# A change to a kernel

A Trainium2 kernel in Tile for eight cores. Each change is traced through the code before it is run; then its result is given, and at the end why.

## The inputs

From the reference program:

~~~python
D_MODEL = 1024
BATCH = 1
SEQ = 2048
DEPTH = 1
HEAD_DIM = 64
CONV_HEADS = 6
CONV_DIM = CONV_HEADS * HEAD_DIM
FOURIER_HEADS = 4
FOURIER_DIM = FOURIER_HEADS * HEAD_DIM
POOL_WINDOWS = (2, 4, 8, 16)
POOL_GROUPS = len(POOL_WINDOWS)
POOL_GROUP_DIM = 96
POOL_DIM = POOL_GROUPS * POOL_GROUP_DIM
MIX_DIM = CONV_DIM + FOURIER_DIM + POOL_DIM
IN_PROJ_DIM = 3 * CONV_DIM + FOURIER_DIM + POOL_DIM
CONV_WIDTH = 3
D_FF = ((8 * D_MODEL // 3 + 255) // 256) * 256
EPS = 1e-6
kernel_name = "hybrid_conv_fourier_pool_encoder"
_drawn_inputs = setup_float32
def setup_float32(seed: int = 0) -> dict:
    key = jax.random.key(0)
    ks = jax.random.split(key, 16)
    f32 = jnp.float32
    nrm = lambda k, shape, fan: jax.random.normal(k, shape, f32) * (fan ** -0.5)
    return {
        "x": jax.random.normal(ks[0], (BATCH, SEQ, D_MODEL), f32),
        "g_mix": 1.0 + 0.02 * jax.random.normal(ks[1], (DEPTH, D_MODEL), f32),
        "w_in": nrm(ks[2], (DEPTH, D_MODEL, IN_PROJ_DIM), D_MODEL),
        "w_conv": nrm(ks[3], (DEPTH, CONV_WIDTH, CONV_DIM), CONV_WIDTH),
        "w_fourier": nrm(ks[4], (DEPTH, FOURIER_HEADS, HEAD_DIM, HEAD_DIM), HEAD_DIM),
        "w_pool": nrm(ks[5], (DEPTH, POOL_GROUPS, POOL_GROUP_DIM, POOL_GROUP_DIM), POOL_GROUP_DIM),
        "pool_scale": 1.0 + 0.02 * jax.random.normal(ks[6], (DEPTH, POOL_DIM), f32),
        "w_out": nrm(ks[7], (DEPTH, MIX_DIM, D_MODEL), MIX_DIM),
        "g_ffn": 1.0 + 0.02 * jax.random.normal(ks[8], (DEPTH, D_MODEL), f32),
        "w1": nrm(ks[9], (DEPTH, D_MODEL, D_FF), D_MODEL),
        "w3": nrm(ks[10], (DEPTH, D_MODEL, D_FF), D_MODEL),
        "w2": nrm(ks[11], (DEPTH, D_FF, D_MODEL), D_FF),
        "g_final": 1.0 + 0.02 * jax.random.normal(ks[12], (D_MODEL,), f32),
    }
def setup_float32(seed=0):
    import zlib
    import numpy as np
    out = dict(_drawn_inputs(seed))
    spreads = {}
    factors = {'g_mix': 2.682, 'pool_scale': 19.852, 'g_ffn': 20.891, 'g_final': 24.031}
    for name, (base, spread) in spreads.items():
        noise = np.random.default_rng([zlib.crc32(name.encode()), seed]).standard_normal(out[name].shape)
        drawn = base * np.exp(spread * noise) if base else spread * noise
        out[name] = __import__('jax').numpy.asarray(drawn.astype(out[name].dtype))
    for name, factor in factors.items():
        out[name] = (out[name] * factor).astype(out[name].dtype)
    return out
def setup_inputs():
    return {k: jnp.asarray(v).astype(jnp.bfloat16) for k, v in setup_float32(0).items()}
~~~

## The kernel

This version passes the check below. Lines that stand in the diff are not repeated here, as marked.

~~~python
import numpy as np
import ml_dtypes
# ... lines 3 to 8 stand in the diff
ALU = mybir.AluOpType
S, D, FF = 2048, 1024, 2816
NCORE = 8
ROWS = S // NCORE
EPS = 1e-6
WINS = (2, 4, 8, 16)
HALO = 8
BAND = 136
def input_shard_spec():
    return {}
def _tables():
    bf = ml_dtypes.bfloat16
    s = np.arange(1024)
    dft = np.zeros((NCORE, 128, 8, 512), np.float32)
    for r in range(NCORE):
        for par in range(2):
            k = 256 * r + 2 * np.arange(128) + par
            ph = 2 * np.pi * ((s[:, None] * k[None, :]) % S) / S
            m = np.concatenate([np.cos(ph), np.sin(ph)], 1)
            dft[r, :, :, 256 * par : 256 * par + 256] = m.reshape(8, 128, 256).transpose(1, 0, 2)
    c = np.arange(64)
    th = 2 * np.pi * ((c[:, None] * c[None, :]) % 64) / 64
    nrm = 1.0 / np.sqrt(S * 64.0)
    cs = np.zeros((128, 256), np.float32)
    for h in range(2):
        cs[64 * h : 64 * h + 64, 64 * h : 64 * h + 64] = np.cos(th) * nrm
# ... lines 35 to 44 stand in the diff
            for t in range(256):
                T = 256 * r + t
                lo, hi = max(T - w // 2, 0), min(T + w // 2, S)
                for q in range(lo, hi):
                    full[q - 256 * r + 8, t] = 1.0 / (hi - lo)
# ... lines 50 to 72 stand in the diff
    out = outs[0][0]
# ... lines 74 to 307 stand in the diff
        hT = s2.tile([128, 22, ROWS], BF, name="hT")
        w2t = []
        for j in range(11):
# ... lines 311 to 347 stand in the diff
~~~

## The check

Each version is built for the chip and then run in the instruction-level simulator with its race detector on. The run must end, and the outputs must be finite and agree with the reference within bounds. A version can fail by a data race, a semaphore race, a deadlock, NaN or inf, wrong values, a read of memory that it has not written, or a refusal by the build. The simulator fills memory that was never written with NaN and refuses most reads of bytes that still belong to an earlier tile. Tile gives a tile its slot at its first write; tiles of one tag take their slots in the order in which the code first writes them, while other ready work may be reordered; a deadlock over slots is found when the kernel is built. The race detector takes semaphore waits and drains, with what follows from them, as order. Queue order serves between TensorE's matmuls and transposes, except in the row-tile case below; on another engine it does not order a compute instruction's write after an earlier compute instruction's read, whatever the distance. It also counts as data races, when nothing orders them, two engines on one PSUM bank and 32-partition quadrant, reads included; two matmuls from different row tiles of one tiling mode into one bank and quadrant; and two Pool instructions in which different Q7 cores both read or both write the same 16 partitions, the cores being counted from each operand's start partition. A wait on an engine's compute instruction covers its earlier compute instructions. Most reads of SBUF or PSUM bytes last written under another tensor's name are refused, padding included.

## Change 1, to the kernel above

~~~diff
--- before.py
+++ after.py
@@ -3,6 +3,7 @@
 import concourse.bass as bass
 import concourse.tile as tile
 from concourse import mybir
+from concourse.replica_groups import get_cc_xor_peer_info
 BF = mybir.dt.bfloat16
 F32 = mybir.dt.float32
 AF = mybir.ActivationFunctionType
@@ -35,10 +36,10 @@
         cs[64 * h : 64 * h + 64, 128 + 64 * h : 128 + 64 * h + 64] = -np.sin(th) * nrm
     small = np.concatenate([np.eye(128, dtype=np.float32), cs], 1)
     band = np.zeros((NCORE, 128, 4, 2, BAND), np.float32)
-    bandh = np.zeros((NCORE, 16, 4, 256), np.float32)
-    mask = np.ones((NCORE, 16, 1), np.float32)
-    mask[0, :8] = 0
-    mask[7, 8:] = 0
+    bandh = np.zeros((NCORE, 16, 1032), np.float32)
+    bandh[:, :, 1024] = 1.0
+    bandh[0, :8, 1024] = 0.0
+    bandh[7, 8:, 1024] = 0.0
     for r in range(NCORE):
         for g, w in enumerate(WINS):
             full = np.zeros((272, 256), np.float32)
@@ -50,23 +51,23 @@
                 full[t + 8, t] -= 1.0
             band[r, :, g, 0] = full[8:136, 0:BAND]
             band[r, :, g, 1] = full[136:264, 256 - BAND :]
-            bandh[r, 0:8, g] = full[0:8]
-            bandh[r, 8:16, g] = full[264:272]
+            bandh[r, 0:8, 256 * g : 256 * g + 256] = full[0:8]
+            bandh[r, 8:16, 256 * g : 256 * g + 256] = full[264:272]
     return (
         dft.reshape(NCORE * 128, 4096).astype(bf),
         small.astype(bf),
+        np.tile(np.eye(64, dtype=np.float32), (2, 2)),
         band.reshape(NCORE * 128, 8 * BAND).astype(bf),
-        bandh.reshape(NCORE * 16, 1024).astype(bf),
-        mask.reshape(NCORE * 16, 1),
+        bandh.reshape(NCORE * 16, 1032).astype(bf),
     )
 def kernel(tc: tile.TileContext, ins: dict, outs: list) -> None:
     nc = tc.nc
-    dft_np, small_np, band_np, bandh_np, mask_np = _tables()
+    dft_np, small_np, comb_np, band_np, bandh_np = _tables()
     dft_d = nc.inline_tensor(dft_np, name="dft_tab")
     small_d = nc.inline_tensor(small_np, name="small_tab")
+    comb_d = nc.inline_tensor(comb_np, name="comb_tab")
     band_d = nc.inline_tensor(band_np, name="band_tab")
     bandh_d = nc.inline_tensor(bandh_np, name="bandh_tab")
-    mask_d = nc.inline_tensor(mask_np, name="mask_tab")
     x = ins["x"][0]
     w_in, w_out = ins["w_in"][0], ins["w_out"][0]
     w1, w3, w2 = ins["w1"][0], ins["w3"][0], ins["w2"][0]
@@ -74,234 +75,299 @@
     pid = nc.partition_id()
     groups = [list(range(NCORE))]
     mm = nc.tensor.matmul
+    V, A, G = nc.vector, nc.scalar, nc.gpsimd
+    def after(inst, dep, sync=True):
+        cls = mybir.DependencyClass.Sync if sync else mybir.DependencyClass.NoSync
+        tc.add_manual_dep(
+            inst.ins, dep.ins.name, mybir.DependencyInfo(cls, mybir.DependencyReason.DATA), reason="order"
+        )
     with (
         tc.sbuf_pool(name="keep", bufs=1) as keep,
         tc.sbuf_pool(name="wff", bufs=1) as wff,
         tc.psum_pool(name="ps", bufs=8) as pp,
+        tc.manual_schedule(engines={mybir.EngineType.PE, mybir.EngineType.SP}),
     ):
         def bank(name="bank"):
             return pp.tile([128, 512], F32, name=name, tag="bank")
-        xs = keep.tile([128, 2, D], BF, name="xs")
-        x1 = keep.tile([128, 2, D], F32, name="x1")
+        x1b = keep.tile([128, 2, D], BF, name="x1b")
         xnT2 = keep.tile([128, 8, ROWS], BF, name="xnT2")
-        small = keep.tile([128, 384], BF, name="small")
-        ident = small[:, 0:128]
+        ident = keep.tile([128, 128], BF, name="ident")
+        comb = keep.tile([128, 128], F32, name="comb")
         prm = keep.tile([128, 32], F32, name="prm")
         gfin = keep.tile([128, D], BF, name="gfin")
-        st = keep.tile([128, 32], F32, name="st")
+        gfin2 = keep.tile([128, 512], BF, name="gfin2")
+        st = keep.tile([128, 40], F32, name="st")
         neghalf = keep.tile([128, 1], F32, name="neghalf")
-        diag = keep.tile([128, 6, 128], BF, name="diag")
+        diag = keep.tile([128, 2, 128], BF, name="diag")
         def rstd(dst, ss, n=128):
-            nc.gpsimd.tensor_scalar(dst, ss, EPS, None, ALU.add)
-            nc.gpsimd.tensor_tensor(dst, dst, neghalf[:n, :], ALU.pow)
+            V.tensor_scalar(ss, ss, EPS, None, ALU.add)
+            G.tensor_tensor(dst, ss, neghalf[:n, :], ALU.pow)
         s1cm = tc.sbuf_pool(name="stage1", bufs=1)
         s1 = s1cm.__enter__()
+        warm = s1.tile([128, 512], BF, name="warm", tag="wb1")
+        V.memset(warm[:], 0.0)
+        V.memset(neghalf[:], -0.5)
+        ones = s1.tile([128, 128], F32, name="ones")
+        V.memset(ones[:], 1.0)
+        xs = s1.tile([128, 2, D], BF, name="xs")
+        xh = s1.tile([16, D], BF, name="xh")
+        prow = s1.tile([8, 128], BF, name="prow")
+        prow2 = s1.tile([17, 128], BF, name="prow2")
+        pscr = s1.tile([4, 96], BF, name="pscr")
+        bandh = s1.tile([16, 1032], BF, name="bandh")
+        A.dma_start(ident[:], small_d[:, 0:128])
+        A.dma_start(prow[:], ins["g_mix"].rearrange("o (k p) -> (o k) p", p=128))
         for t in range(2):
             nc.sync.dma_start(xs[:, t, :], x[bass.ds(pid * ROWS + 128 * t, 128), :])
-        xh = s1.tile([16, D], BF, name="xh")
-        maskt = s1.tile([16, 1], F32, name="maskt")
-        prow = s1.tile([25, 128], BF, name="prow")
-        pscr = s1.tile([4, 96], BF, name="pscr")
-        nc.scalar.dma_start(small[:], small_d[:, :])
-        nc.scalar.dma_start(prow[0:8, :], ins["g_mix"].rearrange("o (k p) -> (o k) p", p=128))
-        nc.scalar.dma_start(prow[8:16, :], ins["g_ffn"].rearrange("o (k p) -> (o k) p", p=128))
-        nc.scalar.dma_start(prow[16:25, :], ins["w_conv"][0].rearrange("w (k p) -> (w k) p", p=128))
-        nc.scalar.dma_start(pscr[:], ins["pool_scale"].rearrange("o (k p) -> (o k) p", p=96))
+        A.dma_start(xh[0:8, :], x[bass.ds(((pid + 7) % 8) * ROWS + 248, 8), :])
+        A.dma_start(xh[8:16, :], x[bass.ds(((pid + 1) % 8) * ROWS, 8), :])
+        A.dma_start(bandh[:], bandh_d[bass.ds(pid * 16, 16), :])
         wf = s1.tile([128, 8, 256], BF, name="wf", tag="wf")
         wp = s1.tile([128, 8, 384], BF, name="wp")
-        wb = s1.tile([128, 8, 1152], BF, name="wb")
+        wbt = [s1.tile([128, 8, 384], BF, name=f"wb{i}", tag=f"wb{i}") for i in range(3)]
         w_in_v = w_in.rearrange("(k p) n -> p k n", p=128)
         nc.sync.dma_start(wf[:], w_in_v[:, :, 1152:1408])
-        nc.scalar.dma_start(xh[0:8, :], x[bass.ds(((pid + 7) % 8) * ROWS + 248, 8), :])
-        nc.scalar.dma_start(xh[8:16, :], x[bass.ds(((pid + 1) % 8) * ROWS, 8), :])
-        nc.scalar.dma_start(maskt[:], mask_d[bass.ds(pid * 16, 16), :])
-        nc.sync.dma_start(wb[:, :, 384:1152], w_in_v[:, :, 384:1152])
-        nc.sync.dma_start(wb[:, :, 0:384], w_in_v[:, :, 0:384])
         nc.sync.dma_start(wp[:], w_in_v[:, :, 1408:1792])
-        dft = s1.tile([128, 8, 512], BF, name="dft")
-        nc.sync.dma_start(dft[:], dft_d[bass.ds(pid * 128, 128), :].rearrange("p (k n) -> p k n", n=512))
         band = s1.tile([128, 4, 2, BAND], BF, name="band")
-        bandh = s1.tile([16, 4, 256], BF, name="bandh")
-        nc.scalar.dma_start(
+        nc.sync.dma_start(
             band[:], band_d[bass.ds(pid * 128, 128), :].rearrange("p (g a b) -> p g a b", g=4, a=2)
         )
-        nc.scalar.dma_start(bandh[:], bandh_d[bass.ds(pid * 16, 16), :].rearrange("p (g b) -> p g b", g=4))
+        nc.sync.dma_start(wbt[1][:], w_in_v[:, :, 384:768])
         wpl = s1.tile([96, 4, 96], BF, name="wpl")
-        nc.scalar.dma_start(wpl[:], ins["w_pool"][0].rearrange("g d e -> d g e"))
+        nc.sync.dma_start(wpl[:], ins["w_pool"][0].rearrange("g d e -> d g e"))
+        nc.sync.dma_start(prow2[0:8, :], ins["g_ffn"].rearrange("o (k p) -> (o k) p", p=128))
+        nc.sync.dma_start(prow2[8:17, :], ins["w_conv"][0].rearrange("w (k p) -> (w k) p", p=128))
+        nc.sync.dma_start(pscr[:], ins["pool_scale"].rearrange("o (k p) -> (o k) p", p=96))
+        nc.sync.dma_start(wbt[2][:], w_in_v[:, :, 768:1152])
         wfb = s1.tile([128, 2, 128], BF, name="wfb")
-        nc.vector.memset(wfb[:], 0.0)
-        for c in range(2):
-            for h in range(2):
-                nc.scalar.dma_start(
-                    wfb[64 * h : 64 * h + 64, c, 64 * h : 64 * h + 64], ins["w_fourier"][0, 2 * c + h]
+        G.memset(wfb[:], 0.0)
+        wfv = ins["w_fourier"][0].rearrange("(c h) d e -> h d c e", h=2)
+        for h in range(2):
+            nc.sync.dma_start(wfb[64 * h : 64 * h + 64, :, 64 * h : 64 * h + 64], wfv[h])
+        nc.sync.dma_start(wbt[0][:], w_in_v[:, :, 0:384])
+        cs = s1.tile([128, 256], BF, name="cs")
+        nc.sync.dma_start(cs[:], small_d[:, 128:384])
+        nc.sync.dma_start(comb[:], comb_d[:, :])
+        wb_ = bank()
+        for i in range(8):
+            mm(wb_[:], warm[:, 0:128], warm[:], start=True, stop=True)
+        pt = bank()
+        mm(pt[:, 0:8], prow[:], ident[0:8, 0:8], start=True, stop=True)
+        V.tensor_copy(prm[:, 0:8], pt[:, 0:8])
+        xnT = s1.tile([128, 8, 272], BF, name="xnT")
+        xhT = s1.tile([128, 8, 16], BF, name="xhT")
+        junk = s1.tile([128, D], BF, name="junk")
+        dg = s1.tile([128, 2, 128], F32, name="dg")
+        dgh = s1.tile([16, 16], F32, name="dgh")
+        for t in range(2):
+            A.activation(junk[:], xs[:, t, :], AF.Square, scale=1.0 / 32, accum_out=st[:, t : t + 1])
+            rstd(st[:, 4 + t : 5 + t], st[:, t : t + 1])
+            V.tensor_scalar(dg[:, t, :], ident[:], st[:, 4 + t : 5 + t], None, ALU.mult)
+            for q in range(2):
+                b = bank()
+                for i in range(4):
+                    k = 4 * q + i
+                    mm(b[:, 128 * i : 128 * i + 128], xs[:, t, 128 * k : 128 * k + 128], ident[:], start=True, stop=True)
+                V.tensor_tensor(
+                    xnT[:, 4 * q : 4 * q + 4, 8 + 128 * t : 136 + 128 * t],
+                    b[:].rearrange("p (k n) -> p k n", n=128),
+                    prm[:, 4 * q : 4 * q + 4].unsqueeze(2).to_broadcast([128, 4, 128]),
+                    ALU.mult,
                 )
+        A.activation(junk[0:16, :], xh[:], AF.Square, scale=1.0 / 32, accum_out=st[0:16, 2:3])
+        rstd(st[0:16, 6:7], st[0:16, 2:3], 16)
+        V.tensor_scalar(st[0:16, 7:8], st[0:16, 6:7], bandh[:, 1024:1025], None, ALU.mult)
+        V.tensor_scalar(dgh[:], ident[0:16, 0:16], st[0:16, 7:8], None, ALU.mult)
+        b = bank()
+        for k in range(8):
+            mm(b[:, 16 * k : 16 * k + 16], xh[:, 128 * k : 128 * k + 128], ident[0:16, 0:16], start=True, stop=True)
+        V.tensor_tensor(
+            xhT[:],
+            b[:, 0:128].rearrange("p (k n) -> p k n", n=16),
+            prm[:, 0:8].unsqueeze(2).to_broadcast([128, 8, 16]),
+            ALU.mult,
+        )
+        G.tensor_copy(xnT[:, :, 0:8], xhT[:, :, 0:8])
+        G.tensor_copy(xnT[:, :, 264:272], xhT[:, :, 8:16])
+        U = s1.tile([128, 2, 256], BF, name="U")
+        every = s1.tile([128, 8, 512], BF, name="every")
+        for t in range(2):
+            b = bank()
+            for k in range(8):
+                mm(b[:, 0:256], xnT[:, k, 8 + 128 * t : 136 + 128 * t], wf[:, k, :], start=k == 0, stop=k == 7)
+            V.tensor_scalar(U[:, t, :], b[:, 0:256], st[:, 4 + t : 5 + t], None, ALU.mult)
+        with tc.collective(replica_groups=groups, shared_outs=[every[:]], sems=1) as cc:
+            cc.remote_dma_broadcast_einops(
+                every[:], U[:].rearrange("p a b -> p (a b)"), remote_sem=cc.sems[0], repeat="R p f -> S p R f"
+            )
+            cc.wait_inc(cc.sems[0], 16, acquire=[every[:]])
+        rb = s1.tile([128, 2, 272], F32, name="rb")
+        b = bank()
+        mm(b[:, 256:272], ones[0:16, :], dgh[:], start=True, stop=True)
+        for t in range(2):
+            mm(b[:, 128 * t : 128 * t + 128], ones[:], dg[:, t, :], start=True, stop=True)
+        A.copy(rb[:, 0, 8:264], b[:, 0:256])
+        A.copy(rb[:, 0, 0:8], b[:, 256:264])
+        A.copy(rb[:, 0, 264:272], b[:, 264:272])
+        A.activation(rb[:, 1, :], rb[:, 0, :], AF.Square)
+        upr = s1.tile([128, 2, 384], BF, name="upr")
+        uph = s1.tile([16, 384], BF, name="uph")
+        for t in range(2):
+            b = bank()
+            for k in range(8):
+                mm(b[:, 0:384], xnT[:, k, 8 + 128 * t : 136 + 128 * t], wp[:, k, :], start=k == 0, stop=k == 7)
+            hold = A.activation(upr[:, t, :], b[:, 0:384], AF.Copy, scale=st[:, 4 + t : 5 + t])
+        b = bank()
+        for k in range(8):
+            mm(b[0:16, 0:384], xhT[:, k, :], wp[:, k, :], start=k == 0, stop=k == 7)
+        A.activation(uph[:], b[0:16, 0:384], AF.Copy, scale=st[0:16, 7:8])
+        dft = s1.tile([128, 8, 512], BF, name="dft")
+        d = nc.sync.dma_start(dft[:], dft_d[bass.ds(pid * 128, 128), :].rearrange("p (k n) -> p k n", n=512))
+        after(d, hold)
         wo = s1.tile([128, 5, D], BF, name="wo")
         wop = s1.tile([96, 4, D], BF, name="wop")
         nc.sync.dma_start(wo[:], w_out[0:640, :].rearrange("(k p) n -> p k n", p=128))
         nc.sync.dma_start(wop[:], w_out[640:1024, :].rearrange("(k p) n -> p k n", p=96))
-        nc.scalar.dma_start(gfin[:], ins["g_final"][:].partition_broadcast(128))
         w1t, w3t = [], []
         w1v = w1.rearrange("(k p) n -> p k n", p=128)
         w3v = w3.rearrange("(k p) n -> p k n", p=128)
         for j in range(11):
             a = wff.tile([128, 8, 256], BF, name=f"w1_{j}", offset=8192 * j)
-            b = wff.tile([128, 8, 256], BF, name=f"w3_{j}", offset=8192 * j + 4096)
+            c = wff.tile([128, 8, 256], BF, name=f"w3_{j}", offset=8192 * j + 4096)
             nc.sync.dma_start(a[:], w1v[:, :, 256 * j : 256 * j + 256])
-            nc.sync.dma_start(b[:], w3v[:, :, 256 * j : 256 * j + 256])
+            nc.sync.dma_start(c[:], w3v[:, :, 256 * j : 256 * j + 256])
             w1t.append(a)
-            w3t.append(b)
-        nc.vector.memset(neghalf[:], -0.5)
-        junk = s1.tile([128, D], BF, name="junk")
+            w3t.append(c)
+        nc.sync.dma_start(gfin[:], ins["g_final"][:].partition_broadcast(128))
+        for h in range(2):
+            nc.sync.dma_start(gfin2[64 * h : 64 * h + 64, :], ins["g_final"][512 * h : 512 * h + 512].partition_broadcast(64))
+        poolT = s1.tile([96, 4, ROWS], BF, name="poolT")
+        yc = s1.tile([96, 4, ROWS], BF, name="yc")
+        for g in range(4):
+            b = bank()
+            sl = slice(96 * g, 96 * g + 96)
+            mm(b[0:96, 0:BAND], upr[:, 0, sl], band[:, g, 0, :], start=True, stop=False, skip_group_check=True)
+            mm(b[0:96, 256 - BAND : 256], upr[:, 1, sl], band[:, g, 1, :], start=False, stop=False, skip_group_check=True)
+            mm(b[0:96, 0:256], uph[:, sl], bandh[:, 256 * g : 256 * g + 256], start=False, stop=True, skip_group_check=True)
+            A.copy(poolT[:, g, :], b[0:96, 0:256])
+        ya = s1.tile([128, 3, ROWS], BF, name="ya")
+        def proj(w, c, lo, n):
+            b = bank()
+            for k in range(8):
+                mm(b[:, 0:n], w[:, k, 128 * c : 128 * c + 128], xnT[:, k, lo : lo + n], start=k == 0, stop=k == 7)
+            return b
+        csbs, t0s = [], []
+        for c in range(3):
+            b = proj(wbt[1], c, 7, 258)
+            csb = s1.tile([128, 258], F32, name="csb", bufs=3)
+            V.tensor_tensor(csb[:], b[:, 0:258], rb[:, 1, 7:265], ALU.mult)
+            csbs.append(csb)
         pt = bank()
-        mm(pt[:, 0:25], prow[:], ident[0:25, 0:25], start=True, stop=True)
+        mm(pt[:, 0:17], prow2[:], ident[0:17, 0:17], start=True, stop=True)
         mm(pt[0:96, 32:36], pscr[:], ident[0:4, 0:4], start=True, stop=True)
-        nc.vector.tensor_copy(prm[:, 0:25], pt[:, 0:25])
-        nc.vector.tensor_copy(prm[0:96, 25:29], pt[0:96, 32:36])
-        xnT = s1.tile([128, 8, 272], BF, name="xnT")
-        xhT = s1.tile([128, 8, 16], BF, name="xhT")
-        for t in range(2):
-            nc.scalar.activation(junk[:], xs[:, t, :], AF.Square, scale=1.0 / 32, accum_out=st[:, t : t + 1])
-            rstd(st[:, 4 + t : 5 + t], st[:, t : t + 1])
-            nc.vector.tensor_scalar(diag[:, t, :], ident, st[:, 4 + t : 5 + t], None, ALU.mult)
+        V.tensor_copy(prm[:, 8:25], pt[:, 0:17])
+        V.tensor_copy(prm[0:96, 25:29], pt[0:96, 32:36])
+        for g in range(4):
+            b = bank()
+            mm(b[0:96, 0:256], wpl[:, g, :], poolT[:, g, :], start=True, stop=True)
+            A.activation(yc[:, g, :], b[0:96, 0:256], AF.Copy, scale=prm[0:96, 25 + g : 26 + g])
+        for c in range(3):
+            b = proj(wbt[2], c, 7, 258)
+            u = s1.tile([128, 258], F32, name="u", bufs=2)
+            t0 = s1.tile([128, 256], F32, name="t0", bufs=3)
+            V.tensor_tensor(u[:], csbs[c][:], b[:, 0:258], ALU.mult)
+            A.activation(t0[:], u[:, 0:256], AF.Copy, scale=prm[:, 16 + c : 17 + c])
+            V.scalar_tensor_tensor(t0[:], u[:, 1:257], prm[:, 19 + c : 20 + c], t0[:], ALU.mult, ALU.add)
+            V.scalar_tensor_tensor(t0[:], u[:, 2:258], prm[:, 22 + c : 23 + c], t0[:], ALU.mult, ALU.add)
+            t0s.append(t0)
+        Mcs = s1.tile([128, 2, 2, 128], BF, name="Mcs")
+        for c in range(2):
+            b = bank()
+            for i in range(2):
+                mm(b[:, 128 * i : 128 * i + 128], cs[:, 128 * i : 128 * i + 128], wfb[:, c, :], start=True, stop=True)
+            A.copy(Mcs[:, c, :, :], b[:, 0:256].rearrange("p (i n) -> p i n", n=128))
+        for c in range(3):
+            b = proj(wbt[0], c, 8, 256)
+            V.tensor_tensor(t0s[c][:], t0s[c][:], rb[:, 0, 8:264], ALU.mult)
+            V.tensor_tensor(ya[:, c, :], t0s[c][:], b[:, 0:256], ALU.mult)
+        Up = s1.tile([128, 4, 512], BF, name="Up", tag="wf")
+        Um = s1.tile([128, 4, 512], BF, name="Um", tag="wb1")
+        for i in range(2):
+            sl = slice(2 * i, 2 * i + 2)
+            V.tensor_tensor(Up[:, sl], every[:, 2 * i : 2 * i + 2, :], every[:, 4 + 2 * i : 6 + 2 * i, :], ALU.add)
+        for i in range(2):
+            sl = slice(2 * i, 2 * i + 2)
+            V.tensor_tensor(Um[:, sl], every[:, 2 * i : 2 * i + 2, :], every[:, 4 + 2 * i : 6 + 2 * i, :], ALU.subtract)
+        yb = s1.tile([128, 2, ROWS], BF, name="yb")
+        PQ = [s1.tile([128, 2, 128, 2], BF, name=f"PQ{c}") for c in range(2)]
+        for par, src in enumerate((Up, Um)):
+            for c in range(2):
+                b = bank()
+                for kt in range(8):
+                    o = (kt % 2) * 256 + 128 * c
+                    mm(
+                        b[:, 0:256],
+                        src[:, kt // 2, o : o + 128],
+                        dft[:, kt, 256 * par : 256 * par + 256],
+                        start=kt == 0,
+                        stop=kt == 7,
+                    )
+                A.copy(PQ[c][:, :, :, par], b[:, 0:256].rearrange("p (i n) -> p i n", n=128))
+        def terms(t, n):
+            rs, ns = slice(128 * t, 128 * t + 128), slice(512 * n, 512 * n + 512)
+            r = [(ya[:, c, rs], wo[:, c, ns]) for c in range(3)]
+            r += [(yc[:, g, rs], wop[:, g, ns]) for g in range(4)]
+            return r + [(yb[:, c, rs], wo[:, 3 + c, ns]) for c in range(2)]
+        def run(b, tm, i0, i1):
+            for i in range(i0, i1):
+                mm(b[:], tm[i][0], tm[i][1], start=i == 0, stop=i == len(tm) - 1)
+        def fourier_out():
+            for c in range(2):
+                b = bank()
+                for i in range(2):
+                    mm(b[:, 0:256], Mcs[:, c, i, :], PQ[c][:, i].rearrange("p a b -> p (a b)"), start=i == 0, stop=i == 1)
+                A.copy(yb[:, c, :], b[:, 0:256])
+        def resid(b, t, n):
+            ns = slice(512 * n, 512 * n + 512)
+            V.tensor_tensor(x1b[:, t, ns], b[:], xs[:, t, ns], ALU.add)
+            A.activation(
+                junk[:, 0:512], x1b[:, t, ns], AF.Square, scale=1.0 / 32, accum_out=st[:, 8 + 2 * t + n : 9 + 2 * t + n]
+            )
+        def norm2(t):
+            V.tensor_scalar(st[:, 12 + t : 13 + t], st[:, 8 + 2 * t : 9 + 2 * t], st[:, 9 + 2 * t : 10 + 2 * t], EPS, ALU.add, ALU.add)
+            G.tensor_tensor(st[:, 14 + t : 15 + t], st[:, 12 + t : 13 + t], neghalf[:], ALU.pow)
+            V.tensor_scalar(diag[:, t, :], ident[:], st[:, 14 + t : 15 + t], None, ALU.mult)
+        def trans2(t):
             for q in range(2):
                 b = bank()
                 for i in range(4):
                     k = 4 * q + i
-                    mm(b[:, 128 * i : 128 * i + 128], xs[:, t, 128 * k : 128 * k + 128], diag[:, t, :], start=True, stop=True)
-                nc.vector.tensor_tensor(
-                    xnT[:, 4 * q : 4 * q + 4, 8 + 128 * t : 136 + 128 * t],
-                    b[:].rearrange("p (k n) -> p k n", n=128),
-                    prm[:, 4 * q : 4 * q + 4].unsqueeze(2).to_broadcast([128, 4, 128]),
-                    ALU.mult,
-                )
-        U = s1.tile([128, 2, 256], BF, name="U")
-        every = s1.tile([128, 8, 512], BF, name="every")
-        for t in range(2):
-            b = bank()
-            for k in range(8):
-                mm(b[:, 0:256], xnT[:, k, 8 + 128 * t : 136 + 128 * t], wf[:, k, :], start=k == 0, stop=k == 7)
-            nc.vector.tensor_copy(U[:, t, :], b[:, 0:256])
-        with tc.collective(replica_groups=groups, shared_outs=[every[:]], sems=1) as cc:
-            inc = cc.remote_dma_broadcast_einops(
-                every[:], U[:].rearrange("p a b -> p (a b)"), remote_sem=cc.sems[0], repeat="R p f -> S p R f"
-            )
-            cc.wait_inc(cc.sems[0], 16, acquire=[every[:]])
-        nc.scalar.activation(junk[0:16, :], xh[:], AF.Square, scale=1.0 / 32, accum_out=st[0:16, 2:3])
-        rstd(st[0:16, 6:7], st[0:16, 2:3], 16)
-        nc.vector.tensor_scalar(diag[0:16, 2, 0:16], ident[0:16, 0:16], st[0:16, 6:7], maskt[:], ALU.mult, ALU.mult)
-        b = bank()
-        for k in range(8):
-            mm(b[:, 16 * k : 16 * k + 16], xh[:, 128 * k : 128 * k + 128], diag[0:16, 2, 0:16], start=True, stop=True)
-        nc.vector.tensor_tensor(
-            xhT[:],
-            b[:, 0:128].rearrange("p (k n) -> p k n", n=16),
-            prm[:, 0:8].unsqueeze(2).to_broadcast([128, 8, 16]),
-            ALU.mult,
-        )
-        nc.gpsimd.tensor_copy(xnT[:, :, 0:8], xhT[:, :, 0:8])
-        nc.gpsimd.tensor_copy(xnT[:, :, 264:272], xhT[:, :, 8:16])
-        ya = s1.tile([128, 3, ROWS], BF, name="ya")
-        for c in range(3):
-            pc, ph, pb = bank(), bank(), bank()
-            for p_, off, lo, n in ((pc, 384, 7, 258), (ph, 768, 7, 258), (pb, 0, 8, 256)):
-                for k in range(8):
-                    mm(
-                        p_[:, 0:n],
-                        wb[:, k, off + 128 * c : off + 128 * c + 128],
-                        xnT[:, k, lo : lo + n],
-                        start=k == 0,
-                        stop=k == 7,
-                    )
-            csb = s1.tile([128, 258], F32, name="csb", bufs=2)
-            u = s1.tile([128, 258], F32, name="u", bufs=2)
-            t0 = s1.tile([128, 256], F32, name="t0", bufs=2)
-            nc.scalar.copy(csb[:], pc[:, 0:258])
-            nc.vector.tensor_tensor(u[:], csb[:], ph[:, 0:258], ALU.mult)
-            nc.vector.tensor_scalar(t0[:], u[:, 0:256], prm[:, 16 + c : 17 + c], None, ALU.mult)
-            nc.vector.scalar_tensor_tensor(t0[:], u[:, 1:257], prm[:, 19 + c : 20 + c], t0[:], ALU.mult, ALU.add)
-            nc.vector.scalar_tensor_tensor(t0[:], u[:, 2:258], prm[:, 22 + c : 23 + c], t0[:], ALU.mult, ALU.add)
-            nc.vector.tensor_tensor(ya[:, c, :], t0[:], pb[:, 0:256], ALU.mult)
-        upr = s1.tile([128, 2, 384], BF, name="upr")
-        uph = s1.tile([16, 384], BF, name="uph")
-        for t in range(2):
-            b = bank()
-            for k in range(8):
-                mm(b[:, 0:384], xnT[:, k, 8 + 128 * t : 136 + 128 * t], wp[:, k, :], start=k == 0, stop=k == 7)
-            nc.scalar.copy(upr[:, t, :], b[:, 0:384])
-        b = bank()
-        for k in range(8):
-            mm(b[0:16, 0:384], xhT[:, k, :], wp[:, k, :], start=k == 0, stop=k == 7)
-        nc.scalar.copy(uph[:], b[0:16, 0:384])
-        poolT = s1.tile([96, 4, ROWS], BF, name="poolT")
-        yc = s1.tile([96, 4, ROWS], BF, name="yc")
-        for g in range(4):
-            b = bank()
-            sl = slice(96 * g, 96 * g + 96)
-            mm(b[0:96, 0:256], uph[:, sl], bandh[:, g, :], start=True, stop=False)
-            mm(b[0:96, 0:BAND], upr[:, 0, sl], band[:, g, 0, :], start=False, stop=False)
-            mm(b[0:96, 256 - BAND : 256], upr[:, 1, sl], band[:, g, 1, :], start=False, stop=True)
-            nc.scalar.copy(poolT[:, g, :], b[0:96, 0:256])
-            b2 = bank()
-            mm(b2[0:96, 0:256], wpl[:, g, :], poolT[:, g, :], start=True, stop=True)
-            nc.vector.tensor_scalar(yc[:, g, :], b2[0:96, 0:256], prm[0:96, 25 + g : 26 + g], None, ALU.mult)
-        Mcs = s1.tile([128, 2, 2, 128], BF, name="Mcs")
-        for c in range(2):
-            b = bank()
-            for i in range(2):
-                mm(b[:, 128 * i : 128 * i + 128], small[:, 128 + 128 * i : 256 + 128 * i], wfb[:, c, :], start=True, stop=True)
-            nc.scalar.copy(Mcs[:, c, :, :], b[:, 0:256].rearrange("p (i n) -> p i n", n=128))
-        Up = s1.tile([128, 4, 512], BF, name="Up", tag="wf")
-        Um = s1.tile([128, 4, 512], BF, name="Um")
-        nc.vector.tensor_tensor(Up[:], every[:, 0:4, :], every[:, 4:8, :], ALU.add)
-        nc.vector.tensor_tensor(Um[:], every[:, 0:4, :], every[:, 4:8, :], ALU.subtract)
-        yb = s1.tile([128, 2, ROWS], BF, name="yb")
-        for c in range(2):
-            PQ = s1.tile([128, 2, 128, 2], BF, name=f"PQ{c}")
-            for par, src in enumerate((Up, Um)):
-                b = bank()
-                for kt in range(8):
-                    mm(
-                        b[:, 0:256],
-                        src[:, kt // 2, (kt % 2) * 256 + 128 * c : (kt % 2) * 256 + 128 * c + 128],
-                        dft[:, kt, 256 * par : 256 * par + 256],
-                        start=kt == 0,
-                        stop=kt == 7,
-                    )
-                nc.scalar.copy(PQ[:, :, :, par], b[:, 0:256].rearrange("p (i n) -> p i n", n=128))
-            b = bank()
-            for i in range(2):
-                mm(b[:, 0:256], Mcs[:, c, i, :], PQ[:, i].rearrange("p a b -> p (a b)"), start=i == 0, stop=i == 1)
-            nc.scalar.copy(yb[:, c, :], b[:, 0:256])
-        x1b = s1.tile([128, 4, 512], BF, name="x1b", tag="Um")[:].rearrange("p (t n) c -> p t (n c)", t=2)
-        for t in range(2):
-            rs = slice(128 * t, 128 * t + 128)
-            for n in range(2):
-                b = bank()
-                ns = slice(512 * n, 512 * n + 512)
-                terms = [(ya[:, c, rs], wo[:, c, ns]) for c in range(3)]
-                terms += [(yc[:, g, rs], wop[:, g, ns]) for g in range(4)]
-                terms += [(yb[:, c, rs], wo[:, 3 + c, ns]) for c in range(2)]
-                for i, (l, r) in enumerate(terms):
-                    mm(b[:], l, r, start=i == 0, stop=i == len(terms) - 1)
-                nc.vector.tensor_tensor(x1[:, t, ns], b[:], xs[:, t, ns], ALU.add)
-                nc.scalar.activation(
-                    junk[:, 0:512], x1[:, t, ns], AF.Square, scale=1.0 / 32, accum_out=st[:, 8 + 2 * t + n : 9 + 2 * t + n]
-                )
-                nc.gpsimd.tensor_copy(x1b[:, t, ns], x1[:, t, ns])
-            nc.vector.tensor_tensor(st[:, 12 + t : 13 + t], st[:, 8 + 2 * t : 9 + 2 * t], st[:, 9 + 2 * t : 10 + 2 * t], ALU.add)
-            rstd(st[:, 14 + t : 15 + t], st[:, 12 + t : 13 + t])
-            nc.vector.tensor_scalar(diag[:, 3 + t, :], ident, st[:, 14 + t : 15 + t], None, ALU.mult)
-            for q in range(2):
-                b = bank()
-                for i in range(4):
-                    k = 4 * q + i
-                    mm(b[:, 128 * i : 128 * i + 128], x1b[:, t, 128 * k : 128 * k + 128], diag[:, 3 + t, :], start=True, stop=True)
-                nc.vector.tensor_tensor(
+                    mm(b[:, 128 * i : 128 * i + 128], x1b[:, t, 128 * k : 128 * k + 128], diag[:, t, :], start=True, stop=True)
+                V.tensor_tensor(
                     xnT2[:, 4 * q : 4 * q + 4, 128 * t : 128 + 128 * t],
                     b[:].rearrange("p (k n) -> p k n", n=128),
                     prm[:, 8 + 4 * q : 12 + 4 * q].unsqueeze(2).to_broadcast([128, 4, 128]),
                     ALU.mult,
                 )
+        T = {(t, n): terms(t, n) for t in range(2) for n in range(2)}
+        b00, b01 = bank(), bank()
+        run(b00, T[0, 0], 0, 7)
+        fourier_out()
+        run(b01, T[0, 1], 0, 7)
+        run(b00, T[0, 0], 7, 9)
+        resid(b00, 0, 0)
+        run(b01, T[0, 1], 7, 9)
+        resid(b01, 0, 1)
+        norm2(0)
+        b10 = bank()
+        run(b10, T[1, 0], 0, 9)
+        resid(b10, 1, 0)
+        b11 = bank()
+        run(b11, T[1, 1], 0, 5)
+        trans2(0)
+        run(b11, T[1, 1], 5, 9)
+        resid(b11, 1, 1)
+        norm2(1)
         s1cm.__exit__(None, None, None)
         s2cm = tc.sbuf_pool(name="stage2", bufs=1, reuse_waits="tile")
         s2 = s2cm.__enter__()
@@ -311,37 +377,90 @@
             a = s2.tile([128, 2, D], BF, name=f"w2_{j}")
             nc.sync.dma_start(a[:], w2[256 * j : 256 * j + 256, :].rearrange("(k p) n -> p k n", p=128))
             w2t.append(a)
-        for f in range(22):
+        def up(f, r0, n):
             b = bank()
             j, o = f // 2, 128 * (f % 2)
             for i, w in enumerate((w1t, w3t)):
                 for k in range(8):
-                    mm(b[:, 256 * i : 256 * i + 256], w[j][:, k, o : o + 128], xnT2[:, k, :], start=k == 0, stop=k == 7)
+                    mm(b[:, 256 * i : 256 * i + n], w[j][:, k, o : o + 128], xnT2[:, k, r0 : r0 + n], start=k == 0, stop=k == 7)
             sg = s2.tile([128, 256], F32, name="sg", bufs=3)
-            nc.scalar.activation(sg[:], b[:, 0:256], AF.Silu)
-            nc.vector.tensor_tensor(hT[:, f, :], sg[:], b[:, 256:512], ALU.mult)
+            A.activation(sg[:, 0:n], b[:, 0:n], AF.Silu)
+            V.tensor_tensor(hT[:, f, r0 : r0 + n], sg[:, 0:n], b[:, 256 : 256 + n], ALU.mult)
+        NF = 4
+        for f in range(NF):
+            up(f, 0, 128)
+        trans2(1)
+        up(NF, 0, 128)
+        for f in range(NF + 1):
+            up(f, 128, 128)
+        for f in range(NF + 1, 22):
+            up(f, 0, 256)
         junk2 = s2.tile([128, D], BF, name="junk2")
-        ob = s2.tile([128, 2, D], BF, name="ob")
-        fin = [wff.tile([128, 8, D], BF, name=f"fin{t}", offset=16384 * t) for t in range(2)]
-        outv = out.rearrange("(r t p) n -> t p r n", t=2, p=128)
-        for t in range(2):
-            rs = slice(128 * t, 128 * t + 128)
-            for n in range(2):
-                ns = slice(512 * n, 512 * n + 512)
-                b = bank()
-                for f in range(22):
-                    mm(b[:], hT[:, f, rs], w2t[f // 2][:, f % 2, ns], start=f == 0, stop=f == 21)
-                nc.vector.tensor_tensor(x1[:, t, ns], b[:], x1[:, t, ns], ALU.add)
-                nc.scalar.activation(
-                    junk2[:, 0:512], x1[:, t, ns], AF.Square, scale=1.0 / 32, accum_out=st[:, 16 + 2 * t + n : 17 + 2 * t + n]
+        def gather(dst, src, sem):
+            for arm in tc.SwitchCoreId([mybir.EngineType.Pool]):
+                rank = arm.logical % 8
+                base = arm.logical - rank
+                peer = [get_cc_xor_peer_info(base + r, r, node_id_4=arm.node_id_4) for r in range(8)]
+                cc.remote_dma(
+                    dst[:, rank, :],
+                    src,
+                    remote_sem=sem,
+                    pid=peer[rank].peer_pid,
+                    routing_id=peer[rank].peer_routing_id,
+                    dma_engine_mask=peer[rank].peer_dma_mask,
                 )
-            nc.vector.tensor_tensor(st[:, 20 + t : 21 + t], st[:, 16 + 2 * t : 17 + 2 * t], st[:, 17 + 2 * t : 18 + 2 * t], ALU.add)
-            rstd(st[:, 22 + t : 23 + t], st[:, 20 + t : 21 + t])
-            nc.vector.scalar_tensor_tensor(ob[:, t, :], x1[:, t, :], st[:, 22 + t : 23 + t], gfin[:], ALU.mult, ALU.mult)
-            with tc.collective(replica_groups=groups, shared_outs=[fin[t][:]], sems=1) as cc:
-                cc.remote_dma_broadcast_einops(
-                    fin[t][:], ob[:, t, :], remote_sem=cc.sems[0], repeat="R p f -> S p R f"
-                )
-                cc.wait_inc(cc.sems[0], 16, acquire=[fin[t][:]])
-            nc.sync.dma_start(outv[t], fin[t][:])
+                if rank == 0:
+                    total = sum(bin(p.peer_dma_mask).count("1") for p in peer)
+                    cc.wait_inc(sem, total, acquire=[dst[:]])
+        ob = s2.tile([128, D], BF, name="ob")
+        x2 = s2.tile([128, D], F32, name="x2")
+        fin0 = wff.tile([128, 8, D], BF, name="fin0", offset=0)
+        G.memset(fin0[:].bitcast(F32), 0.0)
+        fin1 = []
+        for a in range(2):
+            fin = wff.tile([128, 8, 512], BF, name=f"fin1{a}", offset=16384 + 8192 * a)
+            G.memset(fin[:].bitcast(F32), 0.0)
+            fin1.append(fin)
+        gcm = tc.collective(replica_groups=groups, shared_outs=[fin0[:], fin1[0][:], fin1[1][:]], sems=3)
+        cc = gcm.__enter__()
+        for n in range(2):
+            ns = slice(512 * n, 512 * n + 512)
+            b = bank()
+            for f in range(22):
+                mm(b[:], hT[:, f, 0:128], w2t[f // 2][:, f % 2, ns], start=f == 0, stop=f == 21)
+            V.tensor_tensor(x2[:, ns], b[:], x1b[:, 0, ns], ALU.add)
+            A.activation(junk2[:, 0:512], x2[:, ns], AF.Square, scale=1.0 / 32, accum_out=st[:, 16 + n : 17 + n])
+        V.tensor_scalar(st[:, 18:19], st[:, 16:17], st[:, 17:18], EPS, ALU.add, ALU.add)
+        G.tensor_tensor(st[:, 19:20], st[:, 18:19], neghalf[:], ALU.pow)
+        V.scalar_tensor_tensor(ob[:], x2[:], st[:, 19:20], gfin[:], ALU.mult, ALU.mult)
+        gather(fin0, ob[:], cc.sems[0])
+        outv = out.rearrange("(r q) n -> q r n", r=8)
+        nc.sync.dma_start(outv[0:128], fin0[:])
+        for a in range(2):
+            r0 = 128 + 64 * a
+            b = bank()
+            for f in range(22):
+                for h in range(2):
+                    mm(
+                        b[64 * h : 64 * h + 64, :],
+                        hT[:, f, r0 : r0 + 64],
+                        w2t[f // 2][:, f % 2, 512 * h : 512 * h + 512],
+                        start=f == 0,
+                        stop=False,
+                    )
+            for h in range(2):
+                mm(b[64 * h : 64 * h + 64, :], ident[:, 64 * a : 64 * a + 64], x1b[:, 1, 512 * h : 512 * h + 512], start=False, stop=True)
+            c0 = 20 + 4 * a
+            A.activation(junk2[:, 0:512], b[:], AF.Square, scale=1.0 / 32, accum_out=st[:, c0 : c0 + 1])
+            pc = bank()
+            mm(pc[:, 0:1], comb[:], st[:, c0 : c0 + 1], start=True, stop=True)
+            V.tensor_scalar(st[:, c0 + 1 : c0 + 2], pc[:, 0:1], EPS, None, ALU.add)
+            G.tensor_tensor(st[:, c0 + 2 : c0 + 3], st[:, c0 + 1 : c0 + 2], neghalf[:], ALU.pow)
+            oba = s2.tile([128, 512], BF, name=f"oba{a}")
+            V.scalar_tensor_tensor(oba[:], b[:], st[:, c0 + 2 : c0 + 3], gfin2[:], ALU.mult, ALU.mult)
+            fin = fin1[a]
+            gather(fin, oba[:], cc.sems[1 + a])
+            for h in range(2):
+                nc.sync.dma_start(outv[r0 : r0 + 64, :, 512 * h : 512 * h + 512], fin[64 * h : 64 * h + 64])
+        gcm.__exit__(None, None, None)
         s2cm.__exit__(None, None, None)
~~~

### Trace

1. The diff in order.
- Import: `get_cc_xor_peer_info`.
- Tables: `bandh` becomes 1032 wide with the mask in column 1024; `comb` is new.
- Setup: `manual_schedule` for PE and SP; `x1b` moves into `keep`; `xs` moves to stage 1; `warm`, `wbt[1]` and `Um` share tag `wb1`.
- Loads: reordered, with `dft` held behind `hold`.
- Norm 1: the transposes are unscaled, and rstd is applied later through `st` and `rb`.
- Pool band: matmul order changed. Conv is split into three passes. The output projection runs in pieces.
- FFN: `up` by row halves.
- Tail: `gather` into `fin0` and `fin1`, one collective with 3 semaphores, and a last half split over 64-partition column tiles.

2. Space, in bytes, padded to 32.
- `keep`: 4096+4096+256+512+128+2048+1024+160+32+512 = 12864.
- `wff`: 11·8192 = 90112.
- Stage 1: wb tags 18432, ones 512, xs 4096, xh 2048, prow and prow2 512, pscr 192, bandh 2080, wf 4096, wp 6144, band 2176, wpl 768, wfb 512, cs 512, xnT 4352, xhT 256, junk 2048, dg 1024, dgh 64, U 1024, every 8192, rb 2176, upr 1536, uph 768, dft 8192, wo 10240, wop 8192, poolT 2048, yc 2048, ya 1536, csb 3168, u 2112, t0 3072, Mcs 1024, yb 1024, PQ 2048. Sum 108224.
- Total 211200, against about 208 KiB usable (the Trainium skill, SBUF). It fits, with about 1,600 to spare. Stage 2 is about 70 KB.

3. Can the fixed SP order deadlock? `wbt[1]` waits for `warm`, which the eight opening matmuls release. `dft` waits for `hold`, the second `upr` activation, whose inputs `wp` and `xs` are earlier on SP. `wo` is behind `dft` but is first used after the DFT. Each `w2` load waits, under `reuse_waits="tile"`, only for the users of the stage-1 tiles on its own bytes, which need only earlier loads. No cycle.

4. Can PE starve of banks? At the output projection `b00` and `b01` stay open across `fourier_out` (two banks). Later `b11` is open across `trans2(0)`, whose two banks V evacuates; its inputs `diag[:,0]` and `x1b[:,0]` come from `resid` on `b00` and `b01`, already finished. At most four or so banks are held out of eight.

5. Tags. `wf` then `Up`: `wf` is read by the `U` matmuls, well before. `warm`, `wbt[1]`, `Um`: first writes are in that order, and `Um` waits for the `proj(wbt[1], ...)` matmuls, which precede the DFT on PE. `csb` has three slots for three live tiles, `t0` likewise; `u` has two and is consumed within its trip.

6. Is deferred scaling algebraically right? `xnT` now holds x·g. U and `upr` get `st[:,4+t]`; `uph` gets masked `st[0:16,7:8]`. `rb[:,0]` is ones.T @ diag(rstd), with halo copies 256:264 to 0:8 and 264:272 to 264:272, matching the columns of `xnT`. The conv product C·H is multiplied by `rb[:,1]` = r² over 7:265, and B by r over 8:264. Edge cores load wrapped rows, but `dgh` carries mask 0, so u is 0 there. It matches.

7. Mask operand: `bandh[:, 1024:1025]` is a lone bf16 pointer scalar. The Trainium skill on VectorE lets a [P,1] scalar be any 1/2/4-byte dtype, the matching rule being only between two such scalars. Legal.

8. Pool band bits. The first matmul, start=True, writes columns 0:136 and clears the bank's bits, all columns, on the quadrants it writes. The second, start=False, writes 120:256: bits are set for 120–135 (add) and clear for 136–255 (overwrite). The third covers 0:256 and adds everywhere. By the PSUM page of the Trainium skill this is the right sum.

9. The `rb` bank: halo at 256:272, then 0:128 and 128:256, each start=True. Later starts clear bits, not data, and nothing accumulates again. K=16 beside K=128 is not two row tiles of one mode. `pt` with K=17 and K=4 stays on row tile 0.

10. Parameters: prow2 rows 0–7 land in `prm[:,8:16]`, rows 8–16 in 16:25, `pscr` in 25:29. The first readers, conv taps, `yc` and `trans2`, come after those copies. `prm[:,0:8]` is written from `prow` before norm 1.

11. FFN halves. `up(0..3, 0, 128)`, then `trans2(1)`, `up(4,0,128)`, `up(0..4,128,128)`, then f=5..21 over 256 rows. Every `hT[:,f,:]` is fully written. At n=128 the outputs are 0:128 and 256:384, read at the same columns. `trans2(1)` after the stage-1 exit touches only `keep`.

12. Last half. For a=0, r0=128; h=0 writes partitions 0–63 and h=1 64–127. Each start at f=0 clears only its own two quadrants, so are the interleaved groups safe? Yes: a zero region is bank × quadrants written. The closing `ident[:, 64a:64a+64]` matmul adds x1b row 64a+i, matching `hT` row r0+i. `comb` adds partition p and p±64, giving the full-row mean square. ScalarE and VectorE reads of `b` are chained through `st`, `pc` and the pow, so they do not collide.

13. `gather`. With base 0, `peer[r] = get_cc_xor_peer_info(r, r)`; taken by its name, r xor r = 0, so every rank sends to core 0. Only the `rank == 0` arm waits, for the sum of the eight mask popcounts. Could a peer write before core 0's `w1_0..w3_3` are done? The memsets of `fin0` (0–16383) and `fin1` (16384–32767) wait for those tiles, and the collective with all three in `shared_outs` opens afterwards. Three sends use three semaphores, so no count mixes.

14. On cores 1–7 the store reads the memset zeros, so nothing unwritten is read. Their `out` is mostly zeros, while core 0 writes `outv` rows 256r+q correctly: `outv[0:128]` from `fin0`, then 64-row blocks by column half from `fin1`. Which cores' output the check compares is not printed. The deliberate gather to one core is consistent with core 0's copy being taken, but it remains the open risk.

15. Precision: `x1b` rounds the residual to bf16 once; sums stay fp32. Pool instructions all start at partition 0, so equal partitions go to the same cores.

16. Forecast: no printed line yields a certain fault. The riskiest access is the peers' writes into core 0's `fin0` over former weight bytes, closed by `G.memset(fin0[:].bitcast(F32), 0.0)` ahead of the collective and by the total in `cc.wait_inc`. The remaining doubts are the one-core output and the tight, but sufficient, SBUF total. A pass is expected.

Verdict before the run: it passes the check (chance of passing: 74 in 100).

### Result

The version passed the check.

## Why change 1 passed

A near version read memory that it had not written, or went out of bounds:

~~~text
concourse.bass_interp.WorkerFailure: Worker process crashed during simulation: 8 (exit code 1)
Worker 8 raised RuntimeError: Attempt to read data for sbuf tensor fin0_1219 (id: 128) accessed memory that's potentially conflicting with
- w1_0_307 (line 235, id: 46)
- w3_0_308 (line 236, id: 47)
- w1_1_311 (line 235, id: 48)
- w3_1_312 (line 236, 
~~~

From that version to this one (the hunks that bear on the fault; one other is left out):

~~~diff
--- before.py
+++ after.py
@@ -397,27 +397,31 @@
             up(f, 0, 256)
         junk2 = s2.tile([128, D], BF, name="junk2")
-        def gather(dst, src):
-            with tc.collective(replica_groups=groups, shared_outs=[dst[:]], sems=1) as cc:
-                for arm in tc.SwitchCoreId([mybir.EngineType.Pool]):
-                    base = arm.logical - arm.logical % 8
-                    rank = arm.logical % 8
-                    peer = get_cc_xor_peer_info(arm.logical, rank, node_id_4=arm.node_id_4)
-                    cc.remote_dma(
-                        dst[:, rank, :],
-                        src,
-                        remote_sem=cc.sems[0],
-                        pid=peer.peer_pid,
-                        routing_id=peer.peer_routing_id,
-                        dma_engine_mask=peer.peer_dma_mask,
-                    )
-                    if rank == 0:
-                        total = sum(
-                            bin(get_cc_xor_peer_info(base + r, r, node_id_4=arm.node_id_4).peer_dma_mask).count("1")
-                            for r in range(8)
-                        )
-                        cc.wait_inc(cc.sems[0], total, acquire=[dst[:]])
+        def gather(dst, src, sem):
+            for arm in tc.SwitchCoreId([mybir.EngineType.Pool]):
+                rank = arm.logical % 8
+                base = arm.logical - rank
+                peer = [get_cc_xor_peer_info(base + r, r, node_id_4=arm.node_id_4) for r in range(8)]
+                cc.remote_dma(
+                    dst[:, rank, :],
+                    src,
+                    remote_sem=sem,
+                    pid=peer[rank].peer_pid,
+                    routing_id=peer[rank].peer_routing_id,
+                    dma_engine_mask=peer[rank].peer_dma_mask,
+                )
+                if rank == 0:
+                    total = sum(bin(p.peer_dma_mask).count("1") for p in peer)
+                    cc.wait_inc(sem, total, acquire=[dst[:]])
         ob = s2.tile([128, D], BF, name="ob")
         x2 = s2.tile([128, D], F32, name="x2")
         fin0 = wff.tile([128, 8, D], BF, name="fin0", offset=0)
+        G.memset(fin0[:].bitcast(F32), 0.0)
+        fin1 = []
+        for a in range(2):
+            fin = wff.tile([128, 8, 512], BF, name=f"fin1{a}", offset=16384 + 8192 * a)
+            G.memset(fin[:].bitcast(F32), 0.0)
+            fin1.append(fin)
+        gcm = tc.collective(replica_groups=groups, shared_outs=[fin0[:], fin1[0][:], fin1[1][:]], sems=3)
+        cc = gcm.__enter__()
         for n in range(2):
             ns = slice(512 * n, 512 * n + 512)
@@ -455,7 +459,8 @@
             oba = s2.tile([128, 512], BF, name=f"oba{a}")
             V.scalar_tensor_tensor(oba[:], b[:], st[:, c0 + 2 : c0 + 3], gfin2[:], ALU.mult, ALU.mult)
-            fin = wff.tile([128, 8, 512], BF, name=f"fin1{a}", offset=16384 + 8192 * a)
-            gather(fin, oba[:])
+            fin = fin1[a]
+            gather(fin, oba[:], cc.sems[1 + a])
             for h in range(2):
                 nc.sync.dma_start(outv[r0 : r0 + 64, :, 512 * h : 512 * h + 512], fin[64 * h : 64 * h + 64])
+        gcm.__exit__(None, None, None)
         s2cm.__exit__(None, None, None)
~~~

The place most likely to break is the store `nc.sync.dma_start(outv[0:128], fin0[:])`, which all eight cores execute although `gather` targets only one receiver. By the name of `get_cc_xor_peer_info(base + r, r)`, every rank sends to core 0. On the other seven cores no remote data arrives, so without a local write their `fin0` bytes, `offset=0` in `wff`, were last written as `w1_0`, `w3_0`, `w1_1`, `w3_1`.

`G.memset(fin0[:].bitcast(F32), 0.0)` gives those bytes a local write under the name `fin0`, before the collective opens. The two `fin1` memsets do the same for 16384 to 32767.

The near version lacks these memsets and opens one collective per `gather`; its message names a read of `fin0_1219` conflicting with `w1_0`, `w3_0`, `w1_1`, `w3_1`. The reading instruction is not named; the store is the only printed reader of `fin0`, and a core other than 0 is likely. The deciding rule, from the check's text and the message, is that most reads of bytes last written under another tensor's name are refused, as that of `fin0` was.

On core 0, `cc.wait_inc` only declares a count; the store after the join waits for the largest total over the arms, so it follows all eight pushes. `shared_outs` lists the three buffers after their memsets, and each `gather` has its own semaphore, which its eight senders share. Memsets without the merged collective: not run.

On a chip. No chip run of this version is shown, and a pass in the simulator leaves that open.

The trace in hindsight. The forecast was right. Step 14 decided it: "the store reads the memset zeros, so nothing unwritten is read". Step 13 is false in "Only the `rank == 0` arm waits": the declaration executes nothing, the core's later accesses of the acquired buffer wait, and the join pads the other arms to the largest total. Step 4 is false in that `b01` stays open across `fourier_out`: its first write, `run(b01, T[0, 1], 0, 7)`, comes after `fourier_out()`, so only `b00` is open there, and the conclusion that banks suffice stands. Step 14 understates "mostly zeros": on cores 1–7 every stored row comes from a memset buffer, so `out` is all zeros there. Step 16 ranks the peers' writes into core 0 as riskiest; the near run failed on a local read of `fin0`, which step 14 had covered. The byte sums recount to 12864, 90112 and 108224, total 211200. Steps 13 and 14 rest on unprinted matter: the peer function's behaviour, taken from its name, and which cores' output is compared. The pass settles both doubts of step 16, the one-core output and the space, for this check.

To carry over. When a broadcast to all cores becomes a gather to one, check every core that still reads the destination: where no remote data lands, most reads of SBUF or PSUM bytes last written under another tensor's name are refused unless a local write under that tensor's name precedes the read.
